# A change to a kernel

A Trainium2 kernel in raw Bass. Each change is traced through the code before it is run; then its result is given, and at the end why.

## The inputs

From the reference program:

~~~python
D_MODEL = 1024
BATCH = 1
SEQ = 256
DEPTH = 1
CHUNK = 64
Q_BLOCK = 128
EPS = 1e-6
D_ATTN = D_MODEL // 2
HEAD_DIM = 64
N_HEADS = D_ATTN // HEAD_DIM
N_IDX_HEADS = 4
IDX_DIM = 64
TOPK_MAX = 256
D_POOL = D_MODEL // 2
POOL_WINDOWS = (2, 4, 8, 16)
N_POOL_GROUPS = len(POOL_WINDOWS)
POOL_GROUP_DIM = D_POOL // N_POOL_GROUPS
N_BRANCH = 2
N_EXPERTS = 32
TOP_K_EXPERTS = 4
D_EXPERT = D_MODEL
SWIGLU_LIMIT = 7.0
SWIGLU_ALPHA = 1.702
_WIDTHS = (D_ATTN, D_ATTN, D_ATTN, N_IDX_HEADS * IDX_DIM, IDX_DIM, N_IDX_HEADS, D_POOL, N_BRANCH * D_MODEL)
D_IN_PROJ = sum(_WIDTHS)
SPLIT_OFFSETS = tuple(int(v) for v in np.cumsum(_WIDTHS)[:-1])
kernel_name = "hybrid_dsa_pool_moe_block"
_drawn_inputs = setup_inputs
def setup_inputs(seed: int = 0) -> dict:
    key = jax.random.key(seed)
    ks = jax.random.split(key, 20)
    f32 = jnp.float32
    nrm = lambda k, shape, s: jax.random.normal(k, shape, f32) * s
    return {
        "x": nrm(ks[0], (BATCH, SEQ, D_MODEL), 1.0),
        "attn_norm_g": 1.0 + nrm(ks[1], (DEPTH, D_MODEL), 0.05),
        "w_in": nrm(ks[2], (DEPTH, D_MODEL, D_IN_PROJ), D_MODEL ** -0.5),
        "q_norm_g": 1.0 + nrm(ks[3], (DEPTH, HEAD_DIM), 0.05),
        "k_norm_g": 1.0 + nrm(ks[4], (DEPTH, HEAD_DIM), 0.05),
        "pool_w": nrm(ks[5], (DEPTH, N_POOL_GROUPS, POOL_GROUP_DIM, POOL_GROUP_DIM), POOL_GROUP_DIM ** -0.5),
        "pool_b": nrm(ks[6], (DEPTH, D_POOL), 0.02),
        "pool_scale": 1.0 + nrm(ks[7], (DEPTH, D_POOL), 0.05),
        "w_branch_attn": nrm(ks[8], (DEPTH, D_ATTN, D_MODEL), D_ATTN ** -0.5),
        "w_branch_pool": nrm(ks[9], (DEPTH, D_POOL, D_MODEL), D_POOL ** -0.5),
        "w_out": nrm(ks[10], (DEPTH, D_MODEL, D_MODEL), D_MODEL ** -0.5),
        "ffn_norm_g": 1.0 + nrm(ks[11], (DEPTH, D_MODEL), 0.05),
        "router_w": nrm(ks[12], (DEPTH, D_MODEL, N_EXPERTS), D_MODEL ** -0.5),
        "router_b": nrm(ks[13], (DEPTH, N_EXPERTS), 0.01),
        "expert_w1": nrm(ks[14], (DEPTH, N_EXPERTS, D_MODEL, 2 * D_EXPERT), D_MODEL ** -0.5),
        "expert_b1": nrm(ks[15], (DEPTH, N_EXPERTS, 2 * D_EXPERT), 0.02),
        "expert_w2": nrm(ks[16], (DEPTH, N_EXPERTS, D_EXPERT, D_MODEL), D_EXPERT ** -0.5),
        "expert_b2": nrm(ks[17], (DEPTH, N_EXPERTS, D_MODEL), 0.02),
    }
def setup_inputs(seed=0):
    import zlib
    import numpy as np
    out = dict(_drawn_inputs(seed))
    spreads = {}
    factors = {'q_norm_g': 4.13, 'k_norm_g': 3.072, 'expert_b1': 5.503, 'expert_b2': 6.362}
    for name, (base, spread) in spreads.items():
        noise = np.random.default_rng([zlib.crc32(name.encode()), seed]).standard_normal(out[name].shape)
        drawn = base * np.exp(spread * noise) if base else spread * noise
        out[name] = __import__('jax').numpy.asarray(drawn.astype(out[name].dtype))
    for name, factor in factors.items():
        out[name] = (out[name] * factor).astype(out[name].dtype)
    return out
~~~

## The kernel

This version passes the check below. Parts that the changes do not touch are left out, as marked.

~~~python
from contextlib import ExitStack
import concourse.bass as bass
from concourse import mybir
F32 = mybir.dt.float32
I32 = mybir.dt.int32
ALU = mybir.AluOpType
ACT = mybir.ActivationFunctionType
AX_X = mybir.AxisListType.X
P = 128
BANK = 512
EPS = 1e-6
CHUNK = 64
TOPK_MAX = 256
POOL_WINDOWS = (2, 4, 8, 16)
# ... lines 15 to 19 left out
TAKEN = -3.0e38
SLOTS = 64
FIRST_SLOTS = 64
def block_kernel(nc, x, attn_norm_g, w_in, q_norm_g, k_norm_g, pool_w, pool_b, pool_scale,
                 w_branch_attn, w_branch_pool, w_out, ffn_norm_g, router_w, router_b,
                 expert_w1, expert_b1, expert_w2, expert_b2, out):
    _, T, D = x.shape
    HD = q_norm_g.shape[1]
    DA = w_branch_attn.shape[1]
    H = DA // HD
    G = len(POOL_WINDOWS)
    E = router_w.shape[2]
    FE = expert_w2.shape[2]
    IH, ID = 4, 64
    TT = T // P
    KD = D // P
    KA = DA // P
# ... lines 37 to 40 left out
    COL_IQ = 3 * DA
    COL_IK = COL_IQ + IH * ID
    COL_IW = COL_IK + ID
    COL_U = COL_IW + IH
    COL_G = COL_U + DA
    W_IDX = COL_U - COL_IQ
    assert T == 2 * P and D == 1024 and DA == BANK and HD == 64 and FE == D and E == 32
    assert P % CHUNK == 0 and 2 * CHUNK == P and TOPK == CHUNK
    (B_IDX, B_K, B_Q, B_V, B_U, B_G0) = range(6)
    B_WA, B_WP, B_WO = B_G0 + 4, B_G0 + 5, B_G0 + 6
    N_BLOCKS = B_WO + 2
    POSITIONS = 6
    RING = 10
    CHUNK_N = 4096
# ... lines 55 to 58 left out
    with ExitStack() as ctx:
# ... lines 60 to 69 left out
        hT = scratch(0, 0, KD * T).rearrange("p (k t) -> p k t", k=KD)
# ... lines 71 to 81 left out
        ikT = scratch(6, 1536, T)
        relu = scratch(6, 1792, IH * KEYS_ALL).rearrange("p (h n) -> p h n", h=IH)
        score = scratch(7, 1280, KEYS_ALL)
        iwT = score[0:IH, 0:T]
        xs = sb("xs", [P, TT, D])
        xn = sb("xn", [P, TT, D])
        work = sb("work", [P, 8, BANK])
        squares, diffT, pooledT, v = (work[:, 0], work[:, 1:3], work[:, 3:5], work[:, 5:7])
        diffT = diffT.rearrange("p a (b t) -> p (a b) t", b=2)
        pooledT = pooledT.rearrange("p a (b t) -> p (a b) t", b=2)
        uT = xn[:, 0, :].rearrange("p (g t) -> p g t", g=G)
        sumT = xn[:, 1, :].rearrange("p (g t) -> p g t", g=G)
        mergedT = [xn[:, tt, :].rearrange("p (k t) -> p k t", k=KD) for tt in range(TT)]
        x1T = work[:, 1:5].rearrange("p a (b t) -> p a b t", b=4)
        hTe, act_e, gate_e, sig_e, lin_e, actT_e = (work[:, i] for i in range(6))
        out_e, rows_e = work[:, 6], work[:, 7]
        g2_rows = work[0:KD // W1_ROWS, 7, 0:W1_ROWS * P]
        pick = sb("pick", [P, TT, SLOTS])
        put = sb("put", [P, TT, 2 * SLOTS])
        putT = sb("putT", [P, TT * P])
        bias_pick = sb("bias_pick", [P, SLOTS])
        mod_e = sb("mod_e", [P, E])
        b1_rows = sb("b1_rows", [P, BANK])
        ident = sb("ident", [P, P])
        ones = sb("ones", [P, P])
        before = sb("before", [P, P])
        slot_id = sb("slot_id", [P, 2 * SLOTS])
        b2_rows = sb("b2_rows", [P, BANK])
# ... lines 110 to 115 stand in the diff
        V_G1, V_PB, V_PS, V_QK, V_G2 = 0, 8, 12, 16, 18
        pool_wsb = sb("pool_wsb", [P, G, P])
        inv_count = sb("inv_count", [P, G, 16])
        top8 = sb("top8", [P, TT, 8])
        stats = sb("stats", [P, 2, 4 * TT])
        head_ss = sb("head_ss", [P, 2 * TT, H])
        eps = sb("eps", [P, 1])
        neg_max = sb("neg_max", [P, TT, H])
        iw = sb("iw", [P, TT, IH])
# ... lines 125 to 132 left out
        weight = sb("weight", [P, TT, 4 * E])
# ... lines 134 to 137 left out
        bank = [ctx.enter_context(nc.psum_tensor(f"bank{i}", [P, BANK], F32)) for i in range(8)]
        acc = bank[0:4]
        ps_gate, ps_lin, ps_out, ps_gather = bank[4:8]
        x_in = [sem(f"x_in{i}") for i in range(TT)]
        small_in = sem("small_in")
        block_in = [sem(f"block_in{i}") for i in range(N_BLOCKS)]
        b2_in = sem("b2_in")
        chunk_in = [sem(f"chunk_in{i}") for i in range(RING)]
        TAIL = ((0, 2), (2, 3), (3, 4))
# ... lines 147 to 154 stand in the diff
            place_ok most_ok result_dve result_act stored bias_ok""".split()
        s = {n: sem(n) for n in names}
        dve_step, act_step, pool_step = sem("dve_step"), sem("act_step"), sem("pool_step")
        pick_ok, gathered, hTe_ok, gemm1, gate_ok, sig_ok, half_ok, glu_ok = (
            sem(n) for n in "pick_ok gathered hTe_ok gemm1 gate_ok sig_ok half_ok glu_ok".split())
        put_ok, put_ps, put_sb, actT_ps, actT_sb, gemm2, out_ok, lin_ok, rows_ok, rowsT_ps = (
            sem(n) for n in "put_ok put_ps put_sb actT_ps actT_sb gemm2 out_ok lin_ok rows_ok rowsT_ps".split())
        acc_done = sem("acc_done")
        f_w, f_pick, f_ps, f_hT, f_g1, f_gate, f_sig, f_lin, f_half, f_glu, f_actT, f_actTs, f_g2, f_out, f_ids, f_rows, f_rowsT = (
            sem("f_" + n) for n in "w pick ps hT g1 gate sig lin half glu actT actTs g2 out ids rows rowsT".split())
        block = ctx.enter_context(nc.Block())
        class Chain:
            def __init__(self, eng, step):
                self.eng, self.step, self.n = eng, step, 0
            def link(self, ins):
                self.n += 1
                ins.then_inc(self.step, 1)
                self.eng.wait_ge(self.step, self.n)
        def at_block(i):
            return ring[:, i % POSITIONS, :]
        def block_w(i, width, rows=KD):
# ... lines 176 to 181 stand in the diff
            return bank[(2 if h % 2 == 0 else 0) + h // 4][:, (h // 2 % 2) * T:(h // 2 % 2 + 1) * T]
        def prob(tt, h):
            return probs[:, h, KEY_AT[tt]:KEY_AT[tt] + KEYS[tt]]
        PROB_JOBS = [[(0, 4 * j + i, 0) for i in range(4)] for j in range(2)] + [
            [(1, 2 * j + i // 2, i % 2) for i in range(4)] for j in range(4)]
        PROB_AT = {u: BANK * j + P * i for j, job in enumerate(PROB_JOBS) for i, u in enumerate(job)}
        GATE_BANK = [2, 3, 4, 5]
# ... lines 189 to 234 left out
        def transpose_put(pe, dst=ps_out):
# ... lines 236 to 238 left out
        def up_bias(pe, first=True):
            for q in range(4):
                dst = (ps_gate, ps_lin)[q // 2][SLOTS * (q % 2):SLOTS * (q % 2 + 1), :]
# ... lines 242 to 244 left out
        def up(pe, w, c, rows=range(W1_ROWS), bias_first=True):
            for a in rows:
                k = c * W1_ROWS + a
                at = (k % 4) * P + (k // 4) * SLOTS
                for q in range(4):
                    dst = (ps_gate, ps_lin)[q // 2][SLOTS * (q % 2):SLOTS * (q % 2 + 1), :]
# ... lines 251 to 285 left out
        def build_bias_pick(e):
            return nc.vector.tensor_copy(bias_pick[:, :], mod_e[:, bass.ds(e, 1)].to_broadcast([P, SLOTS]))
        def rowsT_out():
            gain = vecs[:, V_G2:V_G2 + KD].rearrange("p (h j a) -> p j h a", h=2, a=1).to_broadcast([P, 4, 2, SLOTS])
            return nc.vector.tensor_tensor(hTe.rearrange("p (j h n) -> p j h n", j=4, h=2),
                                           ps_gather[:, :].rearrange("p (j h n) -> p j h n", j=4, h=2), gain, ALU.mult)
        def halves(parity):
            return slice(SLOTS * parity, SLOTS * (parity + 1))
        @block.sync
        def _(sp):
            for tt in range(TT):
                sp.dma_start(xs[:, tt, :], x[0, tt * P:(tt + 1) * P, :]).then_inc(x_in[tt], 16)
            def used(i):
                done, n = {B_IDX: (s["idx_ps"], 2), B_K: (s["k_ps"], TT), B_Q: (s["q_ps"], TT), B_V: (s["v_ps"], TT),
                           B_U: (s["uT_ps"], 2), B_WA: (s["branch_ps"], 2 * TT), B_WP: (s["branch_ps"], 2 * TT),
                           B_WO: (s["out_ps"], 2 * TT + 1)}.get(i, (s["gate_ps"], TT * (i - B_G0 + 1)))
                sp.wait_ge(done, n)
            def load_block(i):
                if i == B_IDX:
                    dst, src = block_w(i, W_IDX), w_in[0][:, COL_IQ:COL_U]
                elif i < B_WA:
                    col = {B_K: DA, B_Q: 0, B_V: 2 * DA, B_U: COL_U}.get(i, COL_G + (i - B_G0) * BANK)
                    dst, src = block_w(i, BANK), w_in[0][:, col:col + BANK]
                elif i == B_WA:
                    dst, src = block_w(i, D, KA), w_branch_attn[0]
                elif i == B_WP:
                    dst, src = block_w(i, D, KA), w_branch_pool[0]
                else:
                    half = i - B_WO
# ... lines 315 to 321 stand in the diff
            def load_w2(e, c):
                n = w2_chunk(e, c)
                sp.dma_start(chunk_slot(n), w2_dram(e, c)).then_inc(chunk_in[n % RING], 16)
            for i in range(N_BLOCKS):
                load_block(i)
            used(B_G0 + 2)
            load_w1(0, 0)
            sp.wait_ge(s["attn_ps"], TT)
# ... lines 330 to 336 left out
            sp.wait_ge(s["mergedT_ps"], 2 * TT)
# ... lines 338 to 342 left out
            def load_chunk(n, src):
                sp.dma_start(chunk_slot(n), src).then_inc(chunk_in[n % RING], 16)
            def load_step(i, j):
                e = i * TURN + j
                sp.wait_ge(chunk_used, e * 4 - 2)
                load_chunk(w1_chunk(j + 1, 0), w1_dram(e + 1, 0))
                sp.wait_ge(gemm1, e)
                load_chunk(w1_chunk(j + 1, 1), w1_dram(e + 1, 1))
                sp.wait_ge(chunk_used, e * 4 - 1)
                load_chunk(w1_chunk(j + 1, 2), w1_dram(e + 1, 2))
                sp.wait_ge(gemm2, e - 1)
                load_chunk(w1_chunk(j + 1, 3), w1_dram(e + 1, 3))
                for c in range(W2_CHUNKS):
                    sp.wait_ge(chunk_used, e * 4 + c)
                    load_chunk(w2_chunk(j, c), w2_dram(e, c))
            for c in range(W1_CHUNKS - 1):
                sp.wait_ge(chunk_used, c + 1)
                load_w1(2, c)
            sp.wait_ge(gemm1, 1)
            load_w1(2, W1_CHUNKS - 1)
            for c in range(W2_CHUNKS):
                sp.wait_ge(chunk_used, 4 + c)
# ... lines 365 to 371 left out
            sp.wait_ge(chunk_used, 4 * e - 2)
            load_w2(e, 0)
            sp.wait_ge(gemm1, e)
            load_w2(e, 1)
            sp.wait_ge(chunk_used, 4 * e - 1)
            load_w1(e + 1, 0)
            sp.wait_ge(gemm2, e - 1)
            load_w1(e + 1, 1)
            sp.wait_ge(chunk_used, 4 * e)
            load_w1(e + 1, 2)
            sp.wait_ge(chunk_used, 4 * e + 1)
            n, src, half = w1_chunk(e + 1, 3), w1_dram(e + 1, 3), CHUNK_N // 2
            sp.dma_start(chunk_slot(n)[:, 0:half], src[:, 0:half]).then_inc(chunk_in[n % RING], 16)
            sp.dma_start(chunk_slot(n)[:, half:CHUNK_N], src[:, half:CHUNK_N]).then_inc(late_in, 16)
            sp.wait_ge(chunk_used, 4 * e + 2)
            load_w2(e + 1, 0)
            sp.wait_ge(gemm1, e + 1)
            n, src = w2_chunk(e + 1, 1), w2_dram(e + 1, 1)
            for i, (a, b) in enumerate(TAIL):
                sp.dma_start(chunk_slot(n)[:, a * D:b * D], src[:, a * D:b * D]).then_inc(tail_in[i], 16)
            sp.wait_ge(s["most_ok"], 1)
            most_reg = sp.value_load(most_i[0:1, 0:1], min_val=0, max_val=T)
            with sp.If(most_reg > FIRST_SLOTS):
                with sp.Fori(0, PASSES) as r:
                    with sp.Fori(0, E) as e:
                        sp.wait_ge(acc_done, (r * E + e) * (2 * TT) + 2 * TT)
                        for c in range(W1_CHUNKS):
                            sp.dma_start(ring[:, c, :], w1_dram(e, c)).then_inc(f_w, 16)
                        for c in range(W2_CHUNKS):
                            sp.dma_start(ring[:, W1_CHUNKS + c, :], w2_dram(e, c)).then_inc(f_w, 16)
            for j in range(2 * TT):
                tt, cols = j // 2, slice((j % 2) * BANK, (j % 2 + 1) * BANK)
                sp.wait_ge((s["result_dve"], s["result_act"])[j % 2], tt + 1)
                sp.dma_start(out[0, tt * P:(tt + 1) * P, cols], xs[:, tt, cols]).then_inc(s["stored"], 16)
            sp.wait_ge(s["stored"], 16 * 2 * TT)
        @block.gpsimd
        def _(pool):
            chain = Chain(pool, pool_step)
            chain.link(nc.gpsimd.memset(ident[:, :], 0.0))
            nc.gpsimd.affine_select(out=ident[:, :], in_=ident[:, :], compare_op=ALU.not_equal, fill=1.0,
                                    base=0, pattern=[[-1, P]], channel_multiplier=1).then_inc(s["ident_ok"], 1)
            chain.link(nc.gpsimd.memset(ones[:, :], 1.0))
            nc.gpsimd.affine_select(out=before[:, :], in_=ones[:, :], compare_op=ALU.is_gt, fill=0.0,
                                    base=0, pattern=[[1, P]], channel_multiplier=-1).then_inc(s["consts"], 1)
            nc.gpsimd.iota(slot_id[:, :], [[0, 2], [1, SLOTS]], base=1, channel_multiplier=0,
                           allow_small_or_imprecise_dtypes=True).then_inc(s["consts"], 1)
            chain.link(nc.gpsimd.iota(inv_count[:, :, :], [[0, G], [1, 16]], base=1, channel_multiplier=0,
                                      allow_small_or_imprecise_dtypes=True))
            for g, w in enumerate(POOL_WINDOWS):
# ... lines 421 to 426 stand in the diff
                sh, w = 1 << j, POOL_WINDOWS[j]
                nc.gpsimd.tensor_copy(dst[:, j:G, 0:sh], src[:, j:G, 0:sh]).then_inc(pool_step, 1)
                chain.n += 1
                chain.link(nc.gpsimd.tensor_tensor(dst[:, j:G, sh:T], src[:, j:G, sh:T], src[:, j:G, 0:T - sh], ALU.add))
                nc.gpsimd.tensor_tensor(diffT[:, j, 0:w], dst[:, j, 0:w], inv_count[:, j, 0:w], ALU.mult).then_inc(pool_step, 1)
                chain.n += 1
                chain.link(nc.gpsimd.tensor_scalar_mul(diffT[:, j, w:T], dst[:, j, w:T], 1.0 / w))
                nc.gpsimd.tensor_tensor(diffT[:, j, :], diffT[:, j, :], uT[:, j, :], ALU.subtract).then_inc(s["diff_ok"], 1)
                src = dst
        @block.scalar
        def _(act):
            chain = Chain(act, act_step)
            act.dma_start(gain_rows[:, :], attn_norm_g[0].rearrange("(k p) -> k p", p=P)).then_inc(s["gain_in"], 16)
            act.wait_ge(s["vec_ok"], 1)
# ... lines 441 to 457 stand in the diff
                act.dma_start(vec_rows[row:row + n, :], src[0].rearrange("(k p) -> k p", p=P)).then_inc(s["vec_row_ok"], 16)
            for row, src in ((V_QK - V_PB, q_norm_g), (V_QK + 1 - V_PB, k_norm_g)):
                act.dma_start(vec_rows[row:row + 1, :].rearrange("a (h d) -> a h d", h=2),
                              src.rearrange("a (h d) -> a h d", h=1).to_broadcast([1, 2, HD])).then_inc(s["vec_row_ok"], 16)
            act.dma_start(rw[:, :, :].rearrange("p (c k) n -> p c (k n)", k=W1_ROWS), router_w[0].rearrange("(c p k) n -> p c (k n)", p=P, k=W1_ROWS)).then_inc(small_in, 16)
            act.dma_start(rb[:, :], router_b.to_broadcast([P, E])).then_inc(small_in, 16)
            for q in range(4):
                act.dma_start(b1_rows[E * q:E * (q + 1), :], expert_b1[0][:, q * BANK:(q + 1) * BANK]).then_inc(small_in, 16)
            act.dma_start(pool_wsb[:, :, :], pool_w[0].rearrange("g c d -> c g d")).then_inc(small_in, 16)
            act.wait_ge(s["idx_ps"], 1)
# ... lines 468 to 502 stand in the diff
            for tt in range(TT):
                act.wait_ge(s["negmax"], tt + 1)
                for h in range(H):
                    nc.scalar.activation(prob(tt, h), prob(tt, h), ACT.Exp, bias=neg_max[:, tt, h:h + 1],
                                         accum_out=den[:, tt, h:h + 1]).then_inc(s["prob_ok"], 1)
            def sigmoid(c, tt):
# ... lines 509 to 515 stand in the diff
            sigmoid(0, 0)
            sigmoid(0, 1)
            for c in (1, 2):
                for j in ((0, 1), (2, 3))[c - 1]:
                    probT_out(j)
                sigmoid(c, 0)
                for j in ((), (4, 5))[c - 1]:
# ... lines 523 to 525 left out
            for b in range(2):
                act.wait_ge(s["pooled_ps"], b + 1)
                for g in (2 * b, 2 * b + 1):
                    chain.link(nc.scalar.activation(pooledT[:, g, :], bank[b][:, (g % 2) * T:(g % 2 + 1) * T], ACT.Identity,
                                                    bias=vecs[:, V_PB + g:V_PB + g + 1]))
                    nc.scalar.activation(pooledT[:, g, :], pooledT[:, g, :], ACT.Copy,
                                         scale=vecs[:, V_PS + g:V_PS + g + 1]).then_inc(s["pooled_sb"], 1)
            sigmoid(3, 1)
            for j in range(2 * TT):
                act.wait_ge(s["mergedT_ps"], j + 1)
                tt, half = j // 2, j % 2
                nc.scalar.copy(mergedT[tt][:, 4 * half:4 * half + 4, :],
                               bank[6 + half][:, :].rearrange("p (k t) -> p k t", k=4)).then_inc(s["mergedT_sb"], 1)
# ... lines 539 to 541 left out
            def square_sum(tt, at, n, dst):
                chain.link(nc.scalar.activation(hTe[:, 0:n], xs[:, tt, at:at + n], ACT.Square, accum_out=dst))
# ... lines 544 to 549 left out
            nc.scalar.activation(rms0, rms0, ACT.Sqrt, bias=part0, scale=1.0 / D).then_inc(s["x1_rms"], 1)
            for b in range(2):
                act.wait_ge(s["x1T_ps"], b + 1)
                nc.scalar.copy(x1T[:, b, :, :], bank[4 + b][:, :].rearrange("p (k t) -> p k t", k=4)).then_inc(s["x1T_act"], 1)
# ... lines 554 to 560 left out
            nc.scalar.copy(x1T[:, 2, :, :], bank[4][:, :].rearrange("p (k t) -> p k t", k=4)).then_inc(s["x1T_act"], 1)
            act.wait_ge(s["x1_ok"], 5)
            square_sum(1, 3 * BANK // 2, BANK // 2, rms1)
            nc.scalar.activation(rms1, rms1, ACT.Sqrt, bias=more1, scale=1.0 / D).then_inc(s["x1_rms"], 1)
            for tt in range(TT):
                act.wait_ge(s["rt_top"], tt + 1)
                nc.scalar.activation(rexp[:, tt, :], logit[:, tt, :], ACT.Exp, bias=rsum[:, tt, 0:1]).then_inc(s["rt_exp"], 1)
            chain.link(nc.scalar.activation(stats[:, 0, 0:1], eps[:, 0:1], ACT.Sigmoid))
            def sigmoid_gate(e):
                act.wait_ge(gate_ok, e + 1)
                nc.scalar.activation(sig_e, gate_e, ACT.Sigmoid, scale=SWIGLU_ALPHA).then_inc(sig_ok, 1)
            def rows_out(e):
                act.wait_ge(gathered, e)
                nc.scalar.copy(rows_e, ps_gather[:, :]).then_inc(rows_ok, 1)
            def actT_out(e):
                act.wait_ge(actT_ps, e + 1)
                nc.scalar.copy(actT_e, ps_gate[:, :]).then_inc(actT_sb, 1)
            def putT_out(e):
                act.wait_ge(put_ps, e + 1)
                nc.scalar.copy(putT[:, :], ps_out[:, 0:T]).then_inc(put_sb, 1)
            def out_out(e):
                act.wait_ge(gemm2, e + 1)
                nc.scalar.copy(out_e, ps_out[:, :]).then_inc(out_ok, 1)
            sigmoid_gate(0)
            act.wait_ge(put_ps, 1)
            nc.scalar.copy(weightT, ps_out[:, T:2 * T]).then_inc(s["weightT_sb"], 1)
# ... lines 587 to 599 left out
            for h in range(2):
                act.wait_ge(gate_ok, E + h)
                nc.scalar.activation(pairs(sig_e, h), pairs(gate_e, h), ACT.Sigmoid, scale=SWIGLU_ALPHA).then_inc(sig_ok, 1)
            for h in range(2):
                act.wait_ge(actT_ps, E + h)
                nc.scalar.copy(actT_e[:, h * 2 * P:(h + 1) * 2 * P], (ps_gate, ps_lin)[h][:, h * 2 * P:(h + 1) * 2 * P]).then_inc(actT_sb, 1)
            out_out(E - 1)
            act.wait_ge(s["most_ok"], 1)
            most_reg = act.value_load(most_i[0:1, 0:1], min_val=0, max_val=T)
            with act.If(most_reg > FIRST_SLOTS):
                with act.Fori(0, PASSES * E) as n:
                    act.wait_ge(f_ps, n + 1)
                    nc.scalar.copy(putT[:, :], ps_out[:, 0:T])
                    nc.scalar.copy(rows_e, ps_gather[:, :]).then_inc(f_rows, 1)
                    act.wait_ge(f_gate, n + 1)
                    nc.scalar.activation(sig_e, gate_e, ACT.Sigmoid, scale=SWIGLU_ALPHA).then_inc(f_sig, 1)
                    act.wait_ge(f_actT, n + 1)
                    nc.scalar.copy(actT_e, ps_gate[:, :]).then_inc(f_actTs, 1)
                    act.wait_ge(f_g2, n + 1)
                    nc.scalar.copy(out_e, ps_out[:, :]).then_inc(f_out, 1)
                act.wait_ge(acc_done, 2 * TT * (PASSES * E + 1))
            for tt in range(TT):
                act.wait_ge(acc_done, 2 * tt + 2)
                nc.scalar.copy(xs[:, tt, BANK:D], acc[2 * tt + 1][:, :]).then_inc(s["result_act"], 1)
        @block.vector
        def _(dve):
            chain = Chain(dve, dve_step)
# ... lines 627 to 643 stand in the diff
            nc.vector.reciprocal(inv_count[:, :, :], inv_count[:, :, :]).then_inc(s["inv_ok"], 1)
            def norm_heads(n, src, dst):
                dve.wait_ge(s["kq_sq"], n + 1)
                nc.vector.tensor_reduce(head_ss[:, n, :], heads(squares), AX_X, ALU.add).then_inc(s["kq_ss"], 1)
                dve.wait_ge(s["kq_rms"], n + 1)
# ... lines 649 to 657 stand in the diff
                chain.link(nc.vector.tensor_scalar(score[:, keys], relu[:, 0, keys], iw[:, tt, 0:1], None, ALU.mult))
                for h in range(1, IH):
                    chain.link(nc.vector.scalar_tensor_tensor(out=score[:, keys], in0=relu[:, h, keys], scalar=iw[:, tt, h:h + 1],
                                                              in1=score[:, keys], op0=ALU.mult, op1=ALU.add))
                chain.link(nc.vector.memset(score[0:CHUNK, keys.stop - CHUNK:keys.stop], INADMISSIBLE))
                for _ in range(TOPK // 8):
                    chain.link(nc.vector.max(top8[:, tt, :], score[:, keys]))
                    chain.link(nc.vector.match_replace(out=score[:, keys], in_to_replace=top8[:, tt, :],
                                                       in_values=score[:, keys], imm_value=TAKEN))
            nc.vector.tensor_scalar(unselected, score, (TAKEN + INADMISSIBLE) / 2, NOT_SELECTED,
                                    ALU.is_gt, ALU.mult).then_inc(s["mask_ok"], 1)
            for tt in range(TT):
                norm_heads(TT + tt, bank[6 + tt][:, :], qn[:, tt, :])
            dve.wait_ge(s["vec_ps"], 2)
            nc.vector.tensor_copy(vecs[:, V_PB:V_G2], bank[4][:, 0:V_G2 - V_PB]).then_inc(s["vec_ok"], 1)
            nc.vector.tensor_copy(vecs[:, V_G2:V_G2 + KD].rearrange("p (c k) -> p k c", k=W1_ROWS),
                                  bank[4][:, V_G2 - V_PB:V_G2 - V_PB + KD].rearrange("p (k c) -> p k c", k=W1_ROWS)).then_inc(s["vec_ok"], 1)
            dve.wait_ge(s["vec_ok"], 4)
            chain.link(nc.vector.tensor_tensor(qk_gain[:, :], vecs[:, V_QK:V_QK + 1], vecs[:, V_QK + 1:V_QK + 2], ALU.mult))
            chain.link(nc.vector.tensor_scalar(qk_gain[:, :], qk_gain[:, :], HD ** -0.5, None, ALU.mult))
            for tt in range(TT):
                dve.wait_ge(s["qT_ps"], tt + 1)
                nc.vector.tensor_scalar(qT[:, :, tt * P:(tt + 1) * P], bank[6 + tt][:, :].rearrange("p (k t) -> p k t", k=KA),
                                        qk_gain[:, 0:1], None, ALU.mult).then_inc(s["qT_sb"], 1)
            dve.wait_ge(s["mask_ok"], 1)
            for tt in range(TT):
                dve.wait_ge(s["logit_ps"], tt + 1)
                for h in range(H):
                    nc.vector.tensor_tensor_reduce(
                        out=prob(tt, h), in0=logit_ps(tt, h), in1=unselected[:, KEY_AT[tt]:KEY_AT[tt] + KEYS[tt]],
                        scale=1.0, scalar=TAKEN, op0=ALU.add, op1=ALU.max, accum_out=max_l[:, tt, h:h + 1]).then_inc(s["masked"], 1)
                dve.wait_ge(s["masked"], H * (tt + 1))
                nc.vector.tensor_scalar(neg_max[:, tt, :], max_l[:, tt, :], -1.0, None, ALU.mult).then_inc(s["negmax"], 1)
            dve.wait_ge(small_in, 16 * 7)
            gain = vecs[:, V_G2:V_G2 + KD].rearrange("p (k a) -> p k a", a=1).to_broadcast([P, KD, E])
            nc.vector.tensor_tensor(rw[:, :, :], rw[:, :, :], gain, ALU.mult).then_inc(s["rw_ok"], 1)
            for tt in range(TT):
                dve.wait_ge(s["prob_ok"], H * (tt + 1))
# ... lines 696 to 698 left out
                nc.vector.tensor_tensor(heads(attn[:, tt, :]), heads(bank[tt][:, :]), inv, ALU.mult).then_inc(s["attn_ok"], 1)
# ... lines 700 to 702 left out
            dve.wait_ge(s["gate_sb"], 4 * TT)
            for j in range(2 * TT):
                tt, half = j // 2, j % 2
                cols = slice(half * BANK, (half + 1) * BANK)
                g_p = gates[:, tt, D + half * BANK:D + (half + 1) * BANK]
                dve.wait_ge(s["branch_ps"], j + 1)
                nc.vector.tensor_tensor(merged[:, tt, cols], bank[2 + 2 * (j % 2)][:, :], gates[:, tt, cols], ALU.mult).then_inc(dve_step, 1)
                chain.n += 1
                chain.link(nc.vector.tensor_tensor(g_p, bank[3 + 2 * (j % 2)][:, :], g_p, ALU.mult))
                nc.vector.tensor_tensor(merged[:, tt, cols], merged[:, tt, cols], g_p, ALU.add).then_inc(s["merge_ok"], 1)
            def add_out(n, tt, cols, ps):
                dve.wait_ge(s["out_ps"], n)
                nc.vector.tensor_tensor(xs[:, tt, cols], xs[:, tt, cols], ps, ALU.add).then_inc(s["x1_ok"], 1)
            def choose(tt):
# ... lines 717 to 720 left out
                nc.vector.scalar_tensor_tensor(out=logit[:, tt, :], in0=bank[(7, 4)[tt]][:, 0:E],
                                               scalar=rstd, in1=rb[:, :], op0=ALU.mult, op1=ALU.add).then_inc(s["logits2_read"], 1)
# ... lines 723 to 728 left out
                nc.vector.tensor_scalar(rsum[:, tt, 0:1], rt8[:, tt, 0:1], -1.0, None, ALU.mult).then_inc(s["rt_top"], 1)
# ... lines 730 to 763 left out
            def glu(e):
# ... lines 765 to 769 left out
                nc.vector.scalar_tensor_tensor(out=lin_e, in0=lin_e, scalar=1.0, in1=gate_e, op0=ALU.add,
                                               op1=ALU.mult).then_inc(half_ok, 1)
                dve.wait_ge(half_ok, e + 1)
                dve.wait_ge(sig_ok, e + 1)
                nc.vector.tensor_tensor(act_e, lin_e, sig_e, ALU.mult).then_inc(glu_ok, 1)
            def glu_last():
# ... lines 776 to 780 left out
                for h in range(2):
                    dve.wait_ge(gate_ok, E + h)
                    dve.wait_ge(lin_ok, E + h)
                    nc.vector.scalar_tensor_tensor(out=pairs(lin_e, h), in0=pairs(lin_e, h), scalar=1.0, in1=pairs(gate_e, h),
                                                   op0=ALU.add, op1=ALU.mult).then_inc(half_ok, 1)
                    dve.wait_ge(half_ok, E + h)
                    dve.wait_ge(sig_ok, E + h)
                    nc.vector.tensor_tensor(pairs(act_e, h), pairs(lin_e, h), pairs(sig_e, h), ALU.mult).then_inc(glu_ok, 1)
# ... lines 789 to 811 left out
            with dve.If(most_reg > FIRST_SLOTS):
                with dve.Fori(0, PASSES) as r:
                    dve.wait_ge(acc_done, r * (2 * TT * E) + 2 * TT)
                    nc.vector.tensor_scalar(slot_id[:, :], slot_id[:, :], float(SLOTS), None, ALU.add).then_inc(f_ids, 1)
                    with dve.Fori(0, E) as e:
# ... lines 817 to 829 left out
                        nc.vector.scalar_tensor_tensor(out=lin_e, in0=lin_e, scalar=1.0, in1=gate_e, op0=ALU.add,
                                                       op1=ALU.mult).then_inc(f_half, 1)
                        dve.wait_ge(f_half, n + 1)
                        dve.wait_ge(f_sig, n + 1)
                        nc.vector.tensor_tensor(act_e, lin_e, sig_e, ALU.mult).then_inc(f_glu, 1)
                dve.wait_ge(acc_done, 2 * TT * (PASSES * E + 1))
            for tt in range(TT):
                dve.wait_ge(acc_done, 2 * tt + 1)
                nc.vector.tensor_copy(xs[:, tt, 0:BANK], acc[2 * tt][:, :]).then_inc(s["result_dve"], 1)
        @block.tensor
        def _(pe):
            pe.wait_ge(s["ident_ok"], 1)
# ... lines 842 to 864 stand in the diff
                    mm = pe.matmul(dst, hT[:, k, tt * P:(tt + 1) * P], w[:, k, :], start=(k == 0), stop=(k == KD - 1))
                mm.then_inc(done, 1)
            pe.wait_ge(block_in[B_K], 16)
            project(B_K, 0, bank[0][:, :], s["k_ps"])
            pe.wait_ge(s["idx_sb"], 2)
            for tt in range(TT):
# ... lines 871 to 877 stand in the diff
                        rows = slice(ID * r, ID * (r + 1))
# ... lines 879 to 885 stand in the diff
            pe.wait_ge(block_in[B_V], 16)
            pe.wait_ge(s["relu_ok"], 4)
            def transpose_kq(n):
                src, dst, done = (kn, bank[n], s["kT_ps"]) if n < TT else (qn, bank[4 + n], s["qT_ps"])
                pe.wait_ge(s["kq_norm"], n + 1)
                for j in range(KA):
                    mm = pe.transpose(dst[:, j * P:(j + 1) * P], src[:, n % TT, j * P:(j + 1) * P], ident[:, :])
# ... lines 893 to 895 left out
            pe.wait_ge(s["vec_row_ok"], 16 * 5)
            pe.transpose(bank[4][:, 0:V_G2 - V_PB], vec_rows[:, :], ident[0:V_G2 - V_PB, 0:V_G2 - V_PB])
            for a in range(W1_ROWS):
                at = V_G2 - V_PB + a * W1_CHUNKS
                mm = pe.transpose(bank[4][:, at:at + W1_CHUNKS], every(g2_rows, W1_ROWS, a), ident[0:W1_CHUNKS, 0:W1_CHUNKS])
            mm.then_inc(s["vec_ps"], 1)
            project(B_V, 0, bank[2][:, :], s["v_ps"])
            transpose_kq(2)
            transpose_kq(3)
            project(B_V, 1, bank[3][:, :], s["v_ps"])
            pe.wait_ge(s["kT_sb"], TT)
            pe.wait_ge(s["qT_sb"], TT)
            for tt in range(TT):
                if tt:
                    pe.wait_ge(s["v_sb"], TT)
                for h in range(H):
                    rows = slice(HD * (h % 2), HD * (h % 2 + 1))
                    mm = pe.matmul(logit_ps(tt, h), qT[rows, h // 2, tt * P:(tt + 1) * P], kT[rows, h // 2, 0:KEYS[tt]],
                                   start=True, stop=True)
                mm.then_inc(s["logit_ps"], 1)
            pe.wait_ge(block_in[B_U], 16)
            w = block_w(B_U, BANK)
            for g in range(G):
# ... lines 919 to 921 left out
                if g % 2:
                    mm.then_inc(s["uT_ps"], 1)
            def gate(c, tt):
                n = TT * c + tt
                if tt == 0:
                    pe.wait_ge(block_in[B_G0 + c], 16)
                if n >= 4:
                    pe.wait_ge(s["gate_sb"], n - 3)
# ... lines 930 to 941 left out
            pe.wait_ge(s["masked"], 2 * H)
            gate(0, 0)
            gate(0, 1)
            pe.wait_ge(s["uT_sb"], 2)
            pe.wait_ge(s["prob_ok"], H)
# ... lines 947 to 952 left out
            pe.wait_ge(s["prob_ok"], 2 * H)
# ... lines 954 to 979 left out
            def branches(j):
                tt, half = j // 2, j % 2
# ... lines 982 to 1238 left out
~~~

## The check

Each version is built for the chip and then run in the instruction-level simulator with its race detector on. The run must end, and the outputs must be finite and agree with the reference within bounds. A version can fail by a data race, a semaphore race, a deadlock, NaN or inf, wrong values, a read of memory that it has not written, or a refusal by the build. The simulator fills memory that was never written with NaN and refuses most reads of bytes that still belong to an earlier tile. The race detector takes semaphore waits and drains, with what follows from them, as order. Queue order serves between TensorE's matmuls and transposes, except in the row-tile case below; on another engine it does not order a compute instruction's write after an earlier compute instruction's read, whatever the distance. It also counts as data races, when nothing orders them, two engines on one PSUM bank and 32-partition quadrant, reads included; two matmuls from different row tiles of one tiling mode into one bank and quadrant; and two Pool instructions in which different Q7 cores both read or both write the same 16 partitions, the cores being counted from each operand's start partition. A wait on an engine's compute instruction covers its earlier compute instructions. Most reads of SBUF or PSUM bytes last written under another tensor's name are refused, padding included.

## Change 1, to the kernel above

~~~diff
--- before.py
+++ after.py
@@ -110,6 +110,7 @@
         rw = sb("rw", [P, KD, E])
         rb = sb("rb", [P, E])
         unselected = work[:, 3, 0:KEYS_ALL]
+        inv_row = put[:, :, :].rearrange("p a n -> p (a n)")
         gain_rows = pick[0:8, :, :].rearrange("p a n -> p (a n)")
         vec_rows = putT[0:10, 0:P]
         vecs = sb("vecs", [P, 26])
@@ -147,8 +148,8 @@
         tail_in = [sem(f"tail_in{i}") for i in range(len(TAIL))]
         late_in = sem("late_in")
         chunk_used = sem("chunk_used")
-        names = """gain_in consts inv_ok ident_ok vec_row_ok vec_ps vec_ok x_rms x_norm xT_ps hT_dve hT_act
-            idx_ps iw_ps idx_sb iw_sb k_ps q_ps kq_sq kq_ss kq_rms kq_norm dots_ps relu_ok mask_ok v_ps v_sb kT_ps kT_sb qT_ps qT_sb logit_ps masked negmax prob_ok uT_ps uT_sb
+        names = """gain_in idx_late consts inv_ok ident_ok vec_row_ok vec_ps vec_ok x_ss x_rms x_inv inv_diag inv_ps inv_row xT_ps hT_dve hT_act
+            idx_ps ik_sb iw_ps idx_sb iw_sb k_ps q_ps kq_sq kq_ss kq_rms kq_norm dots_ps relu_ok mask_ok v_ps v_sb kT_ps kT_sb qT_ps qT_sb logit_ps masked negmax prob_ok uT_ps uT_sb
             gate_ps gate_sb probT_ps probT_sb attn_ps attn_ok attnT_ps attnT_sb diff_ok
             pooled_ps pooled_sb branch_ps merge_ok mergedT_ps mergedT_sb out_ps x1_ok x1_rms
             x1T_ps x1T_act x1T_dve rw_ok logits2_ps rt_top rt_exp rt_ok weight_ok logits2_read weightT_ps weightT_sb first_pick place_ps
@@ -176,6 +177,14 @@
             return at_block(i)[:, 0:rows * width].rearrange("p (k n) -> p k n", k=rows)
         def heads(ap):
             return ap.rearrange("p (h d) -> p h d", h=H)
+        def inv_rms(tt):
+            return stats[:, 0, TT + tt:TT + tt + 1]
+        def inv_dot(tt):
+            return stats[:, 0, 2 * TT + tt:2 * TT + tt + 1]
+        def inv_iw(tt):
+            return stats[:, 0, 3 * TT + tt:3 * TT + tt + 1]
+        def eps_heads(tt):
+            return stats[:, 1, 2 * TT + 2 + tt:2 * TT + 3 + tt]
         def logit_ps(tt, h):
             if tt == 0:
                 return bank[4 + h % 2][:, (h // 2) * P:(h // 2 + 1) * P]
@@ -315,7 +324,12 @@
                     dst, src = block_w(i, D, KD // 2), w_out[0][half * D // 2:(half + 1) * D // 2, :]
                 if i >= POSITIONS:
                     used(i - POSITIONS)
-                sp.dma_start(dst, src.rearrange("(k p) n -> p k n", p=P)).then_inc(block_in[i], 16)
+                src = src.rearrange("(k p) n -> p k n", p=P)
+                if i == B_IDX:
+                    sp.dma_start(dst[:, 0:KD // 2, :], src[:, 0:KD // 2, :]).then_inc(block_in[i], 16)
+                    sp.dma_start(dst[:, KD // 2:KD, :], src[:, KD // 2:KD, :]).then_inc(s["idx_late"], 16)
+                else:
+                    sp.dma_start(dst, src).then_inc(block_in[i], 16)
             def load_w1(e, c):
                 n = w1_chunk(e, c)
                 sp.dma_start(chunk_slot(n), w1_dram(e, c)).then_inc(chunk_in[n % RING], 16)
@@ -421,6 +435,11 @@
                 nc.gpsimd.tensor_scalar_min(inv_count[:, g, :], inv_count[:, g, :], float(w)).then_inc(s["consts"], 1)
             pool.wait_ge(s["uT_sb"], 2)
             pool.wait_ge(s["inv_ok"], 1)
+            pool.wait_ge(s["inv_row"], 1)
+            for g in range(G):
+                nc.gpsimd.tensor_tensor(uT[:, g, :], uT[:, g, :], inv_row, ALU.mult).then_inc(pool_step, 1)
+                chain.n += 1
+            pool.wait_ge(pool_step, chain.n)
             src = uT
             for j in range(G):
                 dst = (sumT, diffT)[j % 2]
@@ -441,17 +460,17 @@
             chain.link(nc.scalar.activation(stats[:, 0, 0:1], eps[:, 0:1], ACT.Sqrt))
             for tt in range(TT):
                 act.wait_ge(x_in[tt], 16)
-                chain.link(nc.scalar.activation(work[:, 1 + 2 * tt:3 + 2 * tt, :].rearrange("p a n -> p (a n)"), xs[:, tt, :],
-                                                ACT.Square, accum_out=stats[:, 0, tt:tt + 1]))
+                nc.scalar.activation(work[:, 1 + 2 * tt:3 + 2 * tt, :].rearrange("p a n -> p (a n)"), xs[:, tt, :],
+                                     ACT.Square, accum_out=stats[:, 0, tt:tt + 1]).then_inc(s["x_ss"], 1)
+                act.wait_ge(s["x_ss"], tt + 1)
                 nc.scalar.activation(stats[:, 0, TT + tt:TT + tt + 1], stats[:, 0, tt:tt + 1], ACT.Sqrt,
                                      bias=eps[:, 0:1], scale=1.0 / D).then_inc(s["x_rms"], 1)
             act.wait_ge(s["vec_ok"], 2)
-            for tt in range(TT):
-                act.wait_ge(s["xT_ps"], 2 * tt + 2)
-                for j in range(4):
-                    k = 4 + j
-                    nc.scalar.activation(hT[:, k, tt * P:(tt + 1) * P], bank[2 * tt + 1][:, j * P:(j + 1) * P], ACT.Copy,
-                                         scale=vecs[:, V_G1 + k:V_G1 + k + 1]).then_inc(s["hT_act"], 1)
+            act.wait_ge(s["xT_ps"], 2 * TT)
+            for j in range(4):
+                k = 4 + j
+                nc.scalar.activation(hT[:, k, P:T], bank[2 * TT - 1][:, j * P:(j + 1) * P], ACT.Copy,
+                                     scale=vecs[:, V_G1 + k:V_G1 + k + 1]).then_inc(s["hT_act"], 1)
             act.dma_start(g2_rows, ffn_norm_g[0].rearrange("(c n) -> c n", n=W1_ROWS * P)).then_inc(s["vec_row_ok"], 16)
             for col, src, n in ((V_PB, pool_b, 4), (V_PS, pool_scale, 4)):
                 row = col - V_PB
@@ -468,35 +487,35 @@
             nc.scalar.copy(iqT[:, :, :], bank[4][:, :].rearrange("p (b t) -> p b t", b=2)).then_inc(s["idx_sb"], 1)
             act.wait_ge(s["idx_ps"], 2)
             nc.scalar.copy(iwT, bank[5][ID:ID + IH, 0:T]).then_inc(s["idx_sb"], 1)
-            for r in range(2):
-                nc.scalar.copy(ikT[ID * r:ID * (r + 1), :], bank[5][0:ID, 0:T]).then_inc(s["idx_sb"], 1)
             act.wait_ge(s["iw_ps"], 1)
-            nc.scalar.mul(iw[:, :, :], bank[6][:, 0:TT * IH].rearrange("p (a h) -> p a h", a=TT), IH ** -0.5).then_inc(s["iw_sb"], 1)
-            def square_heads(n, src):
+            act.wait_ge(s["x_inv"], 3 * TT)
+            for tt in range(TT):
+                nc.scalar.activation(iw[:, tt, :], bank[6][:, tt * IH:(tt + 1) * IH], ACT.Copy, scale=inv_iw(tt)).then_inc(s["iw_sb"], 1)
+            def square_heads(n, src, tt):
                 if n:
                     act.wait_ge(s["kq_ss"], n)
                 nc.scalar.activation(squares, src, ACT.Square).then_inc(s["kq_sq"], 1)
                 act.wait_ge(s["kq_ss"], n + 1)
-                nc.scalar.activation(head_ss[:, n, :], head_ss[:, n, :], ACT.Sqrt, bias=eps[:, 0:1],
+                nc.scalar.activation(head_ss[:, n, :], head_ss[:, n, :], ACT.Sqrt, bias=eps_heads(tt),
                                      scale=1.0 / HD).then_inc(s["kq_rms"], 1)
             for tt in range(TT):
                 act.wait_ge(s["k_ps"], tt + 1)
-                square_heads(tt, bank[tt][:, :])
+                square_heads(tt, bank[tt][:, :], tt)
             for tt in range(TT):
                 act.wait_ge(s["dots_ps"], tt + 1)
                 for r in range(2):
                     src = bank[2 + 2 * tt + r][:, 0:2 * KEYS[tt]].rearrange("p (b n) -> p b n", b=2)
                     dst = relu[:, r:IH:2, KEY_AT[tt]:KEY_AT[tt] + KEYS[tt]]
-                    nc.scalar.activation(dst, src, ACT.Relu, scale=ID ** -0.5).then_inc(s["relu_ok"], 1)
+                    nc.scalar.activation(dst, src, ACT.Relu, scale=inv_dot(tt)).then_inc(s["relu_ok"], 1)
             for tt in range(TT):
                 act.wait_ge(s["q_ps"], tt + 1)
-                square_heads(TT + tt, bank[6 + tt][:, :])
+                square_heads(TT + tt, bank[6 + tt][:, :], tt)
             for tt in range(TT):
                 act.wait_ge(s["kT_ps"], tt + 1)
                 nc.scalar.copy(kT[:, :, tt * P:(tt + 1) * P], bank[tt][:, :].rearrange("p (k t) -> p k t", k=KA)).then_inc(s["kT_sb"], 1)
             for tt in range(TT):
                 act.wait_ge(s["v_ps"], tt + 1)
-                nc.scalar.copy(v[:, tt, :], bank[2 + tt][:, :]).then_inc(s["v_sb"], 1)
+                nc.scalar.activation(v[:, tt, :], bank[2 + tt][:, :], ACT.Copy, scale=inv_rms(tt)).then_inc(s["v_sb"], 1)
             for b in range(2):
                 act.wait_ge(s["uT_ps"], b + 1)
                 nc.scalar.copy(uT[:, 2 * b:2 * b + 2, :], bank[6 + b][:, :].rearrange("p (g t) -> p g t", g=2)).then_inc(s["uT_sb"], 1)
@@ -509,7 +528,7 @@
                 n = TT * c + tt
                 act.wait_ge(s["gate_ps"], n + 1)
                 nc.scalar.activation(gates[:, tt, c * BANK:(c + 1) * BANK], bank[GATE_BANK[n % 4]][:, :],
-                                     ACT.Sigmoid).then_inc(s["gate_sb"], 1)
+                                     ACT.Sigmoid, scale=inv_rms(tt)).then_inc(s["gate_sb"], 1)
             def probT_out(j):
                 act.wait_ge(s["probT_ps"], j + 1)
                 nc.scalar.copy(probsT[:, j * BANK:(j + 1) * BANK], bank[6 + j % 2][:, :]).then_inc(s["probT_sb"], 1)
@@ -627,17 +646,28 @@
             nc.vector.memset(eps[:, :], EPS).then_inc(s["vec_ok"], 1)
             dve.wait_ge(s["vec_ps"], 1)
             nc.vector.tensor_copy(vecs[:, V_G1:V_PB], ps_out[:, V_G1:V_PB]).then_inc(s["vec_ok"], 1)
-            for tt in range(TT):
+            gain = vecs[:, V_G1:V_G1 + KD].rearrange("p (k a) -> p k a", a=1).to_broadcast([P, KD, P])
+            dve.wait_ge(s["vec_ok"], 2)
+            def scale_xT(tt, b):
+                dve.wait_ge(s["xT_ps"], 2 * tt + b + 1)
+                nc.vector.tensor_tensor(hT[:, 4 * b:4 * b + 4, tt * P:(tt + 1) * P], bank[2 * tt + b][:, :].rearrange("p (k t) -> p k t", k=4),
+                                        gain[:, 4 * b:4 * b + 4, :], ALU.mult).then_inc(s["hT_dve"], 1)
+            def invert_rms(tt):
                 dve.wait_ge(s["x_rms"], tt + 1)
-                chain.link(nc.vector.reciprocal(stats[:, 0, TT + tt:TT + tt + 1], stats[:, 0, TT + tt:TT + tt + 1]))
-                nc.vector.tensor_scalar(xn[:, tt, :], xs[:, tt, :], stats[:, 0, TT + tt:TT + tt + 1], None, ALU.mult).then_inc(s["x_norm"], 1)
-            dve.wait_ge(s["vec_ok"], 2)
-            for tt in range(TT):
-                dve.wait_ge(s["xT_ps"], 2 * tt + 1)
-                gain = vecs[:, V_G1:V_G1 + 4].rearrange("p (k a) -> p k a", a=1).to_broadcast([P, 4, P])
-                nc.vector.tensor_tensor(hT[:, 0:4, tt * P:(tt + 1) * P], bank[2 * tt][:, :].rearrange("p (k t) -> p k t", k=4),
-                                        gain, ALU.mult).then_inc(s["hT_dve"], 1)
+                chain.link(nc.vector.reciprocal(inv_rms(tt), inv_rms(tt)))
+                nc.vector.tensor_scalar(weight[:, tt, :], ident[:, :], inv_rms(tt), None, ALU.mult).then_inc(s["inv_diag"], 1)
+            scale_xT(0, 0)
+            scale_xT(0, 1)
             dve.wait_ge(s["ident_ok"], 1)
+            invert_rms(0)
+            scale_xT(1, 0)
+            invert_rms(1)
+            for tt in range(TT):
+                nc.vector.tensor_scalar(inv_dot(tt), inv_rms(tt), ID ** -0.5, None, ALU.mult).then_inc(s["x_inv"], 1)
+                nc.vector.tensor_scalar(inv_iw(tt), inv_rms(tt), IH ** -0.5, None, ALU.mult).then_inc(s["x_inv"], 1)
+                nc.vector.tensor_scalar(eps_heads(tt), stats[:, 0, tt:tt + 1], EPS / D, EPS * EPS, ALU.mult, ALU.add).then_inc(s["x_inv"], 1)
+            dve.wait_ge(s["inv_ps"], 1)
+            nc.vector.tensor_copy(inv_row, bank[7][:, 0:T]).then_inc(s["inv_row"], 1)
             chain.link(nc.vector.tensor_reduce(mod_e[:, :], ident[:, :].rearrange("p (q e) -> p e q", q=4), AX_X, ALU.add))
             build_bias_pick(0).then_inc(s["bias_ok"], 1)
             dve.wait_ge(s["consts"], 2 + G)
@@ -649,9 +679,13 @@
                 chain.link(nc.vector.reciprocal(head_ss[:, n, :], head_ss[:, n, :]))
                 inv = head_ss[:, n, :].rearrange("p (h a) -> p h a", a=1).to_broadcast([P, H, HD])
                 nc.vector.tensor_tensor(heads(dst), heads(src), inv, ALU.mult).then_inc(s["kq_norm"], 1)
+            dve.wait_ge(s["inv_row"], 1)
+            dve.wait_ge(s["idx_ps"], 2)
+            for r in range(2):
+                nc.vector.tensor_tensor(ikT[ID * r:ID * (r + 1), :], bank[5][0:ID, 0:T], inv_row[0:ID, :], ALU.mult).then_inc(s["ik_sb"], 1)
             for tt in range(TT):
                 norm_heads(tt, bank[tt][:, :], kn[:, tt, :])
-            dve.wait_ge(s["iw_sb"], 1)
+            dve.wait_ge(s["iw_sb"], TT)
             for tt in range(TT):
                 keys = slice(KEY_AT[tt], KEY_AT[tt] + KEYS[tt])
                 dve.wait_ge(s["relu_ok"], 2 * tt + 2)
@@ -842,23 +876,39 @@
             pe.wait_ge(s["gain_in"], 16)
             pe.transpose(ps_out[:, V_G1:V_PB], gain_rows[:, :], ident[0:8, 0:8]).then_inc(s["vec_ps"], 1)
             for tt in range(TT):
-                pe.wait_ge(s["x_norm"], tt + 1)
+                pe.wait_ge(x_in[tt], 16)
                 for b in range(2):
                     for j in range(4):
-                        mm = pe.transpose(bank[2 * tt + b][:, j * P:(j + 1) * P], xn[:, tt, (4 * b + j) * P:(4 * b + j + 1) * P], ident[:, :])
+                        mm = pe.transpose(bank[2 * tt + b][:, j * P:(j + 1) * P], xs[:, tt, (4 * b + j) * P:(4 * b + j + 1) * P], ident[:, :])
                     mm.then_inc(s["xT_ps"], 1)
-            pe.wait_ge(s["hT_dve"], TT)
-            pe.wait_ge(s["hT_act"], 4 * TT)
-            pe.wait_ge(s["vec_ok"], 2)
+            def index(dst, cols, tt, half, first):
+                w = block_w(B_IDX, W_IDX)
+                for k in range(half * KD // 2, (half + 1) * KD // 2):
+                    mm = pe.matmul(dst, w[:, k, cols], hT[:, k, tt * P:(tt + 1) * P], start=(first and k == 0), stop=(k == KD - 1), skip_group_check=True)
+                return mm
+            def index_all(tt, half):
+                for b in range(2):
+                    mm = index(bank[4][:, b * T + tt * P:b * T + (tt + 1) * P], slice(b * P, (b + 1) * P), tt, half, tt == 0 and b == 0)
+                if tt == TT - 1 and half == 1:
+                    mm.then_inc(s["idx_ps"], 1)
+                mm = index(bank[5][0:ID + IH, tt * P:(tt + 1) * P], slice(IH * ID, W_IDX), tt, half, tt == 0)
+                if tt == TT - 1 and half == 1:
+                    mm.then_inc(s["idx_ps"], 1)
+            pe.wait_ge(s["hT_dve"], 1)
             pe.wait_ge(block_in[B_IDX], 16)
-            w = block_w(B_IDX, W_IDX)
-            for b in range(2):
-                for k in range(KD):
-                    mm = pe.matmul(bank[4][:, b * T:(b + 1) * T], w[:, k, b * P:(b + 1) * P], hT[:, k, :], start=(k == 0), stop=(k == KD - 1))
-            mm.then_inc(s["idx_ps"], 1)
-            for k in range(KD):
-                mm = pe.matmul(bank[5][0:ID + IH, 0:T], w[:, k, IH * ID:W_IDX], hT[:, k, :], start=(k == 0), stop=(k == KD - 1))
-            mm.then_inc(s["idx_ps"], 1)
+            index_all(0, 0)
+            pe.wait_ge(s["hT_dve"], 2)
+            pe.wait_ge(s["idx_late"], 16)
+            index_all(0, 1)
+            pe.wait_ge(s["hT_dve"], 3)
+            index_all(1, 0)
+            pe.wait_ge(s["hT_act"], 4)
+            pe.wait_ge(s["consts"], 1)
+            pe.wait_ge(s["inv_diag"], TT)
+            for tt in range(TT):
+                mm = pe.matmul(bank[7][:, tt * P:(tt + 1) * P], ones[:, :], weight[:, tt, :], start=True, stop=True)
+            mm.then_inc(s["inv_ps"], 1)
+            index_all(1, 1)
             def project(i, tt, dst, done):
                 w = block_w(i, BANK)
                 for k in range(KD):
@@ -871,7 +921,7 @@
                 mm = pe.transpose(bank[6][:, tt * IH:(tt + 1) * IH], iwT[:, tt * P:(tt + 1) * P], ident[0:IH, 0:IH])
             mm.then_inc(s["iw_ps"], 1)
             project(B_K, 1, bank[1][:, :], s["k_ps"])
-            pe.wait_ge(s["idx_sb"], 4)
+            pe.wait_ge(s["ik_sb"], 2)
             for tt in range(TT):
                 for b in range(2):
                     for r in range(2):
@@ -879,7 +929,7 @@
                         mm = pe.matmul(bank[2 + 2 * tt + r][:, b * KEYS[tt]:(b + 1) * KEYS[tt]], iqT[rows, b, tt * P:(tt + 1) * P],
                                        ikT[rows, 0:KEYS[tt]], start=True, stop=True)
                 mm.then_inc(s["dots_ps"], 1)
-            pe.wait_ge(s["iw_sb"], 1)
+            pe.wait_ge(s["iw_sb"], TT)
             pe.wait_ge(block_in[B_Q], 16)
             for tt in range(TT):
                 project(B_Q, tt, bank[6 + tt][:, :], s["q_ps"])
~~~

### Trace

1. Inventory of the hunks, in order.
   - `inv_row` is a 256-column view of `put`.
   - Semaphores added: `idx_late x_ss x_inv inv_diag inv_ps inv_row ik_sb`. Removed: `x_norm`.
   - Helpers over `stats` [P,2,8]: row 0 columns 2-3 `inv_rms`, 4-5 `inv_dot`, 6-7 `inv_iw`; row 1 columns 6-7 `eps_heads`.
   - SP: the B_IDX block load is split in two, on `block_in[0]` and `idx_late`.
   - Pool: `uT` is multiplied by `inv_row`.
   - ACT: `x_ss`; only hT k=4..7 of tile 1; ikT copies gone; new scales for iw, relu, v and gates; a new bias for head norms.
   - DVE: `scale_xT`, `invert_rms`, six `x_inv` operations, copy of bank 7 to `inv_row`, ikT multiply.
   - PE: transposes read `xs`; `index` runs by token tile and k half; a diagonal matmul goes to bank 7; waits change to `ik_sb` and `iw_sb` TT.

2. Is the algebra preserved? Let r be the inverse RMS of a token. hT now lacks r. Query-side dots get `scale=inv_dot(tt)` = r/8 inside Relu, and r>0. Key-side ikT is multiplied by `inv_row`. iw gets r/2. v gets r and gates get r inside Sigmoid, both per token partition. uT gets r along the free dimension. Every slice of w_in is covered.
   For k and q, true normalisation equals u/sqrt(m + EPS/r²), where 1/r² = ss/D + EPS. `eps_heads` is ss·EPS/D + EPS², which is exact. The values agree up to fp32 rounding.

3. PE start. `pe.wait_ge(x_in[tt], 16)` replaces the `x_norm` wait, and `xs` is the DMA target, so the transposes read landed data. Banks 0,1,2,3 give `xT_ps` 1,2,3,4. DVE waits 1, 2, 3 for banks 0, 1, 2; ACT waits 4 for bank 3. PE never writes a bank being read, and ACT and DVE never share one. hT columns are disjoint: DVE writes three quarters, ACT writes k=4..7 of tile 1.

4. Did the removed `vec_ok` wait on PE guard bank 6? DVE reads `ps_out` before `vec_ok` reaches 2, and waits for that 2 before any `scale_xT`. PE's `hT_dve` 1 therefore covers the read. The closure variable `gain` is rebound only later in the DVE function, after all three calls.

5. PE index counts. `index_all(0,0)` runs k=0..3 after `hT_dve` 1 and `block_in` 16. `(0,1)` runs k=4..7 after `hT_dve` 2 and `idx_late` 16. `(1,0)` needs `hT_dve` 3. `(1,1)` needs `hT_act` 4, exactly the four increments ACT makes. Each half load has its own semaphore, so no partial count can satisfy a wait.

6. Are accumulations lost in bank 4? Start is true only for tt=0, b=0, k=0. It clears the bits over the bank's four quadrants. b=1 and both tt=1 regions then meet clear bits in columns of their own, so their k=0 overwrites and k=1..7 adds. In bank 5 the start at tt=0, k=0 covers three quadrants for 68 partitions; tt=1 uses columns 128:256, still clear. The Trainium skill's PSUM page allows `first_mm` only on the first matmul issued there with disjoint columns, and this is that form. `skip_group_check=True` is set.

7. `idx_ps` reaches 1 after b=1, tt=1, k=7, when all bank 4 writes are issued and complete in order; it reaches 2 after bank 5. ACT reads bank 4 at 1 while PE writes bank 5. `used(B_IDX)` waits 2, the last read of the weights.

8. Bank 5 then has two readers. ACT reads `bank[5][ID:ID + IH]`, partitions 64-67, quadrant 2. DVE reads `bank[5][0:ID]`, quadrants 0 and 1, for both r. Different quadrants may be accessed together, so there is no conflict. The DVE inputs are one PSUM and one SBUF operand, both from partition 0; output starts at 0 or 64.

9. Bank 7. PE waits `consts` 1; `ones` was written by a linked memset before the increment. It also waits `inv_diag` 2, covering `weight[:, tt, :]`, 128 columns each (4E). ones.T times the diagonal gives r[j] in every partition. The second start clears bits only, and tile 0 is not accumulated further. DVE copies after `inv_ps` 1. The next PE write of bank 7 is B_Q tile 1, after `ik_sb` 2; the ikT operations follow DVE's own wait on `inv_row` 1. The bank is free by then.

10. DVE chain. `ident_ok` is waited before `invert_rms(0)`; the reciprocal is linked before the diagonal and the `x_inv` operations. ss is read after `x_rms`, which follows `x_ss` on ACT. Do ACT readers see the six values? `act.wait_ge(s["x_inv"], 3 * TT)` is 6, before iw, head squares, relu, v and gates. All six increments come from DVE.

11. Banks 4 and 5 for dots of tile 1: `idx_sb` 2 covers ACT's iqT and iwT copies, and `ik_sb` 2 covers DVE's reads and ikT. Bank 2 was released by `hT_dve` 3 and bank 3 by `hT_act` 4. Bank 6 is rewritten by B_Q only after `iw_sb` 2, the two ACT scalings. DVE overwrites score, which holds iwT, after the same 2; `iw_ps` preceded them.

12. Deadlock? DVE waits `inv_ps`; PE gets there from `inv_diag` 2, issued before that wait. DVE next waits `idx_ps` 2, which PE reaches without needing DVE again. PE goes through B_K 0, iw transposes and B_K 1, then `ik_sb`, already obtainable. ACT's `iw_ps` precedes that wait too, so no cycle appears.

13. Pool. It waits `uT_sb` 2 and `inv_row` 1. Four in-place multiplies touch separate g, all from partition 0, so each Q7 core keeps its own partitions. `chain.n` rises by four and Pool waits on it before the first shift. The final subtract reads scaled uT, as the algebra needs.

14. Borrowed storage. `put` and `weight` are written before their early reads and keep their tensor names. Their later routing writes come after x1, downstream of `diff_ok`, pooling and the gates through PE and DVE waits. Stats is reused by the x1 sums after `gate_sb` and `out_ps`. The exact columns of the x1 names are in left-out lines, but the early readers have all finished. The dropped xn write leaves its first write to ACT's uT copy, before Pool reads it.

15. Limits. No SBUF tensor is added, and a net six semaphores are added to roughly 160. Pointer scales on Copy, Relu and Sigmoid are ordinary operands. The remaining exposure is rounding at the top-64 or expert cut, which is small in fp32.

16. Forecast: no fault was found. The riskiest new access is the pair of readers on bank 5, closed by `bank[5][0:ID, 0:T]` against `bank[5][ID:ID + IH, 0:T]` lying in different quadrants. The reuse of bank 7 is closed by `pe.wait_ge(s["ik_sb"], 2)`. The version should pass.

Verdict before the run: it passes the check (chance of passing: 86 in 100).

### Result

The version passed the check. It also gave the right result on a Trainium2 chip.

## Why change 1 passed

A near version failed with a data race:

~~~text
PsumBankConflict: PSUM bank conflict (core 0): PE WRITE(bank6) and the earlier Activation READ(bank6) both use PSUM bank 6, partitions 0-31, and nothing orders them: the earlier instruction is Activation instruction #26 and engine PE is only synchronized with Activation instructions through #25.
Prior Instruction I-569 : ACT Activation out=[dt.float32@iw_set+4:[[8, 128], [1, 4]]] in=[dt.float32@bank6_set+4:[[512, 128], [1, 4]], 0, dt.float32@stats_set+7:[[16, 128], [1, 1]], 0] func=ActivationFunctionType.Copy  update:S[iw_sb]++1
[cut]
~~~

From that version to this one:

~~~diff
--- before.py
+++ after.py
@@ -882,15 +882,15 @@
                         mm = pe.transpose(bank[2 * tt + b][:, j * P:(j + 1) * P], xs[:, tt, (4 * b + j) * P:(4 * b + j + 1) * P], ident[:, :])
                     mm.then_inc(s["xT_ps"], 1)
-            def index(dst, cols, tt, half):
+            def index(dst, cols, tt, half, first):
                 w = block_w(B_IDX, W_IDX)
                 for k in range(half * KD // 2, (half + 1) * KD // 2):
-                    mm = pe.matmul(dst, w[:, k, cols], hT[:, k, tt * P:(tt + 1) * P], start=(k == 0), stop=(k == KD - 1), skip_group_check=True)
+                    mm = pe.matmul(dst, w[:, k, cols], hT[:, k, tt * P:(tt + 1) * P], start=(first and k == 0), stop=(k == KD - 1), skip_group_check=True)
                 return mm
             def index_all(tt, half):
                 for b in range(2):
-                    mm = index(bank[4][:, b * T + tt * P:b * T + (tt + 1) * P], slice(b * P, (b + 1) * P), tt, half)
+                    mm = index(bank[4][:, b * T + tt * P:b * T + (tt + 1) * P], slice(b * P, (b + 1) * P), tt, half, tt == 0 and b == 0)
                 if tt == TT - 1 and half == 1:
                     mm.then_inc(s["idx_ps"], 1)
-                mm = index(bank[5][0:ID + IH, tt * P:(tt + 1) * P], slice(IH * ID, W_IDX), tt, half)
+                mm = index(bank[5][0:ID + IH, tt * P:(tt + 1) * P], slice(IH * ID, W_IDX), tt, half, tt == 0)
                 if tt == TT - 1 and half == 1:
                     mm.then_inc(s["idx_ps"], 1)
@@ -930,5 +930,5 @@
                                        ikT[rows, 0:KEYS[tt]], start=True, stop=True)
                 mm.then_inc(s["dots_ps"], 1)
-            pe.wait_ge(s["iw_sb"], 1)
+            pe.wait_ge(s["iw_sb"], TT)
             pe.wait_ge(block_in[B_Q], 16)
             for tt in range(TT):
~~~

Two places could most easily have broken, and the near version differs in both.

The added loop makes two `iw_sb` increments, one per `iw[:, tt, :]` scaling, each reading bank 6. PE then overwrites that bank with `project(B_Q, tt, bank[6 + tt][:, :], s["q_ps"])`. This version waits `pe.wait_ge(s["iw_sb"], TT)`, so both reads are done. The near version waited for 1. The message names the tile 1 read (`bank6_set+4`, I-569) and says PE is synchronized only through #25, while that read is #26. The PE write is likely B_Q tile 0; the cut message does not show it. In the starting kernel one `nc.scalar.mul` read both tiles, so 1 was enough.

The rule is in the message and on the Trainium skill's PSUM page: two engines on one bank and quadrant need an order, reads included.

The other place is the start flag. With `start=(k == 0)`, b=1 would clear the bits of b=0 after its k=0..3, and k=4 would overwrite that partial sum. `start=(first and k == 0)` leaves one start per bank, in disjoint columns, which the PSUM page allows. The near run stopped at the race, so this wrong value was not compared with the reference.

The trace in hindsight. The forecast was right. Steps 6 and 11 decided it: step 6 shows one start each for banks 4 and 5, and step 11 ties the rewrite of bank 6 to `iw_sb` 2.

Step 12 is false in "DVE next waits `idx_ps` 2". After `inv_ps` the printed DVE code first waits its own `dve_step`, `consts` 2 + G and `inv_row` 1; Pool and DVE supply these without `idx_ps`, so no cycle follows.

Step 15 is false in "roughly 160": the printed declarations give 146 before the change and 152 after.

Step 14 rested partly on left-out routing and x1 lines. The pass settles that doubt for the simulator, and the correct chip result agrees. Step 16 called bank 5 the riskiest access, while the near run broke on bank 6.

To carry over. When one evacuation of a PSUM bank is split into several instructions that each increment the semaphore, raise every wait on it that guards the bank's reuse to the new count. When a matmul group is split and interleaved with others in its bank and quadrant, keep the start flag only on the first matmul issued there, with disjoint columns.
